# A change to a kernel

A Trainium2 kernel in Tile for eight cores. Each change is traced through the code before it is run; then its result is given, and at the end why.

## The reference

~~~python
import math
import jax, jax.numpy as jnp
from jax import lax
import numpy as np
D_MODEL = 2048
BATCH = 1
SEQ = 1024
DEPTH = 1
HEAD_DIM = 64
N_Q_HEADS = D_MODEL // 128
N_KV_HEADS = 4
Q_PER_KV = N_Q_HEADS // N_KV_HEADS
ATTN_W = N_Q_HEADS * HEAD_DIM
KV_W = N_KV_HEADS * HEAD_DIM
WINDOW = 128
BLOCK = 128
SSM_W = D_MODEL // 2
GROUP = 16
N_GROUPS = SSM_W // GROUP
STATE = 64
IN_SIZES = (ATTN_W, KV_W, KV_W, ATTN_W, SSM_W, SSM_W, D_MODEL, D_MODEL)
IN_W = sum(IN_SIZES)
NORM_EPS = 1e-6
kernel_name = "hybrid_swa_sink_s5_gated_merge"
def rms_norm(x, w):
    xf = x.astype(jnp.float32)
    y = xf * lax.rsqrt(jnp.mean(xf * xf, axis=-1, keepdims=True) + NORM_EPS)
    return (y * w.astype(jnp.float32)).astype(x.dtype)
def sliding_window_attention(q, k, v, sinks):
    b, l = q.shape[0], q.shape[1]
    nb = l // BLOCK
    qb = q.reshape(b, nb, BLOCK, N_KV_HEADS, Q_PER_KV, HEAD_DIM)
    kb = k.reshape(b, nb, BLOCK, N_KV_HEADS, HEAD_DIM)
    vb = v.reshape(b, nb, BLOCK, N_KV_HEADS, HEAD_DIM)
    k_prev = jnp.concatenate([jnp.zeros_like(kb[:, :1]), kb[:, :-1]], axis=1)
    v_prev = jnp.concatenate([jnp.zeros_like(vb[:, :1]), vb[:, :-1]], axis=1)
    kk = jnp.concatenate([k_prev, kb], axis=2)
    vv = jnp.concatenate([v_prev, vb], axis=2)
    scale = 1.0 / math.sqrt(HEAD_DIM)
    scores = jnp.einsum('bnqgrd,bnsgd->bngrqs', qb, kk).astype(jnp.float32) * scale
    q_loc = jnp.arange(BLOCK)[:, None] + BLOCK
    k_loc = jnp.arange(2 * BLOCK)[None, :]
    diff = q_loc - k_loc
    k_abs = (jnp.arange(nb)[:, None, None] - 1) * BLOCK + k_loc[None]
    valid = (diff >= 0)[None] & (diff < WINDOW)[None] & (k_abs >= 0)
    scores = jnp.where(valid[None, :, None, None], scores, -1e30)
    sink = jnp.broadcast_to(
        sinks.astype(jnp.float32).reshape(1, 1, N_KV_HEADS, Q_PER_KV, 1, 1),
        scores.shape[:-1] + (1,))
    probs = jax.nn.softmax(jnp.concatenate([scores, sink], axis=-1), axis=-1)[..., :-1]
    out = jnp.einsum('bngrqs,bnsgd->bnqgrd', probs.astype(v.dtype), vv)
    return out.reshape(b, l, ATTN_W)
def s5_ssm(u, A_re, A_im, log_dt, B_re, B_im, C_re, C_im, D_skip):
    dt = jnp.exp(log_dt)[:, None]
    mag = jnp.exp(dt * A_re)
    ab_re = mag * jnp.cos(dt * A_im)
    ab_im = mag * jnp.sin(dt * A_im)
    num_re = ab_re - 1.0
    num_im = ab_im
    den = A_re * A_re + A_im * A_im
    cf_re = (num_re * A_re + num_im * A_im) / den
    cf_im = (num_im * A_re - num_re * A_im) / den
    bu_re = jnp.einsum('blgh,gph->blgp', u, B_re)
    bu_im = jnp.einsum('blgh,gph->blgp', u, B_im)
    b_re = cf_re * bu_re - cf_im * bu_im
    b_im = cf_re * bu_im + cf_im * bu_re
    a_re = jnp.broadcast_to(ab_re, b_re.shape)
    a_im = jnp.broadcast_to(ab_im, b_im.shape)
    def combine(e1, e2):
        a1r, a1i, b1r, b1i = e1
        a2r, a2i, b2r, b2i = e2
        return (a2r * a1r - a2i * a1i,
                a2r * a1i + a2i * a1r,
                a2r * b1r - a2i * b1i + b2r,
                a2r * b1i + a2i * b1r + b2i)
    _, _, s_re, s_im = lax.associative_scan(combine, (a_re, a_im, b_re, b_im), axis=1)
    y = (jnp.einsum('blgp,ghp->blgh', s_re, C_re)
         - jnp.einsum('blgp,ghp->blgh', s_im, C_im)
         + D_skip * u)
    return y
def setup_float32(seed: int = 0) -> dict:
    key = jax.random.key(0)
    ks = jax.random.split(key, 20)
    f32 = jnp.float32
    n = jnp.arange(STATE, dtype=f32)
    x = jax.random.normal(ks[0], (BATCH, SEQ, D_MODEL), f32)
    norm_w = 1.0 + 0.02 * jax.random.normal(ks[1], (D_MODEL,), f32)
    w_in = jax.random.normal(ks[2], (D_MODEL, IN_W), f32) * D_MODEL ** -0.5
    q_norm_w = 1.0 + 0.02 * jax.random.normal(ks[3], (HEAD_DIM,), f32)
    k_norm_w = 1.0 + 0.02 * jax.random.normal(ks[4], (HEAD_DIM,), f32)
    sinks = jax.random.normal(ks[5], (N_Q_HEADS,), f32)
    w_attn_proj = jax.random.normal(ks[6], (ATTN_W, D_MODEL), f32) * ATTN_W ** -0.5
    A_re = -0.5 + 0.01 * jax.random.normal(ks[7], (N_GROUPS, STATE), f32)
    A_im = math.pi * n[None, :] + 0.01 * jax.random.normal(ks[8], (N_GROUPS, STATE), f32)
    log_dt = jax.random.uniform(ks[9], (N_GROUPS,), f32, math.log(1e-3), math.log(1e-1))
    b_scale = (2.0 * GROUP) ** -0.5
    B_re = jax.random.normal(ks[10], (N_GROUPS, STATE, GROUP), f32) * b_scale
    B_im = jax.random.normal(ks[11], (N_GROUPS, STATE, GROUP), f32) * b_scale
    c_scale = (2.0 * STATE) ** -0.5
    C_re = jax.random.normal(ks[12], (N_GROUPS, GROUP, STATE), f32) * c_scale
    C_im = jax.random.normal(ks[13], (N_GROUPS, GROUP, STATE), f32) * c_scale
    D_skip = jax.random.normal(ks[14], (N_GROUPS, GROUP), f32)
    w_glu = jax.random.normal(ks[15], (SSM_W, 2 * SSM_W), f32) * SSM_W ** -0.5
    b_glu = 0.01 * jax.random.normal(ks[16], (2 * SSM_W,), f32)
    w_ssm_proj = jax.random.normal(ks[17], (SSM_W, D_MODEL), f32) * SSM_W ** -0.5
    w_out = jax.random.normal(ks[18], (D_MODEL, D_MODEL), f32) * D_MODEL ** -0.5
    return {"x": x, "norm_w": norm_w, "w_in": w_in, "q_norm_w": q_norm_w,
            "k_norm_w": k_norm_w, "sinks": sinks, "w_attn_proj": w_attn_proj,
            "A_re": A_re, "A_im": A_im, "log_dt": log_dt, "B_re": B_re, "B_im": B_im,
            "C_re": C_re, "C_im": C_im, "D_skip": D_skip, "w_glu": w_glu,
            "b_glu": b_glu, "w_ssm_proj": w_ssm_proj, "w_out": w_out}
def reference_float32(x, norm_w, w_in, q_norm_w, k_norm_w, sinks, w_attn_proj, A_re, A_im,
              log_dt, B_re, B_im, C_re, C_im, D_skip, w_glu, b_glu, w_ssm_proj, w_out):
    b, l, _ = x.shape
    split_pts = list(np.cumsum(IN_SIZES)[:-1])
    f32 = jnp.float32
    for _layer in range(DEPTH):
        h = rms_norm(x, norm_w)
        proj = h @ w_in
        q, k, v, a_gate, u, z, g_a, g_s = jnp.split(proj, split_pts, axis=-1)
        q = rms_norm(q.reshape(b, l, N_Q_HEADS, HEAD_DIM), q_norm_w)
        k = rms_norm(k.reshape(b, l, N_KV_HEADS, HEAD_DIM), k_norm_w)
        v = v.reshape(b, l, N_KV_HEADS, HEAD_DIM)
        attn = sliding_window_attention(q, k, v, sinks)
        y_a = (attn * jax.nn.silu(a_gate)) @ w_attn_proj
        u_g = u.reshape(b, l, N_GROUPS, GROUP).astype(f32)
        y_ssm = s5_ssm(u_g, A_re.astype(f32), A_im.astype(f32), log_dt.astype(f32),
                       B_re.astype(f32), B_im.astype(f32), C_re.astype(f32),
                       C_im.astype(f32), D_skip.astype(f32))
        y_ssm = jax.nn.gelu(y_ssm.reshape(b, l, SSM_W)).astype(x.dtype)
        glu_a, glu_b = jnp.split(y_ssm @ w_glu + b_glu, 2, axis=-1)
        y_s = (glu_a * jax.nn.sigmoid(glu_b) * jax.nn.silu(z)) @ w_ssm_proj
        merged = jax.nn.sigmoid(g_a) * y_a + jax.nn.sigmoid(g_s) * y_s
        x = x + merged @ w_out
    return x
_drawn_inputs = setup_float32
def setup_float32(seed=0):
    import zlib
    import numpy as np
    out = dict(_drawn_inputs(seed))
    spreads = {}
    factors = {'norm_w': 8.0,
     'q_norm_w': 8.0,
     'k_norm_w': 8.0,
     'sinks': 120.986,
     'A_re': 64.0,
     'A_im': 64.0,
     'log_dt': 64.0,
     'B_re': 64.0,
     'B_im': 64.0,
     'C_re': 64.0,
     'C_im': 64.0,
     'b_glu': 56.206}
    for name, (base, spread) in spreads.items():
        noise = np.random.default_rng([zlib.crc32(name.encode()), seed]).standard_normal(out[name].shape)
        drawn = base * np.exp(spread * noise) if base else spread * noise
        out[name] = __import__('jax').numpy.asarray(drawn.astype(out[name].dtype))
    for name, factor in factors.items():
        out[name] = (out[name] * factor).astype(out[name].dtype)
    return out
def setup_inputs():
    return {k: jnp.asarray(v).astype(jnp.bfloat16) for k, v in setup_float32(0).items()}
def reference(**inputs):
    out = reference_float32(**{k: v.astype(jnp.float32) for k, v in inputs.items()})
    return jax.tree.map(lambda v: v.astype(jnp.bfloat16), out)
~~~

## The kernel

This version passes the check below. Parts that the changes do not touch are left out, as marked.

~~~python
import math
from concourse import mybir
import concourse.bass as bass
from concourse.replica_groups import PhysicalAddress, get_dma_mask_from_physical, logical_to_physical_core_id
BF = mybir.dt.bfloat16
F32 = mybir.dt.float32
AF = mybir.ActivationFunctionType
ALU = mybir.AluOpType
AX = mybir.AxisListType
MAGIC = 12582912.0
TURN = 6.283185
PIECES = [(0, 2), (2, 2), (4, 4), (8, 4), (12, 4)]
GROUPS = [list(range(8))]
SEGS = [(0, 256), (256, 256), (512, 256), (768, 128), (896, 128)]
def input_shard_spec():
    r = ("core_a", "core_b", "hbm")
    return {
        "A_re": (r, None), "A_im": (r, None), "log_dt": (r,),
        "B_re": (r, None, None), "B_im": (r, None, None),
        "C_re": (r, None, None), "C_im": (r, None, None),
        "D_skip": (r, None), "sinks": (r,),
        "w_attn_proj": (None, r), "w_ssm_proj": (None, r),
    }
def kernel(tc, ins, outs):
    nc = tc.nc
    V, A, G, T = nc.vector, nc.scalar, nc.gpsimd, nc.tensor
# ... lines 27 to 33 left out
    def chip(arm):
        first = arm.logical - arm.logical % 8
        return arm.logical % 8, [logical_to_physical_core_id(first + r, arm.node_id_4, trn_type="TRN2") for r in range(8)]
    def engines(a, b):
        return bin(get_dma_mask_from_physical(a, b)).count("1")
    def after(dma, inst):
        tc.add_manual_dep(dma.ins, inst.ins.name, mybir.DependencyInfo(
            mybir.DependencyClass.Sync, mybir.DependencyReason.DATA), reason="load order")
    from contextlib import ExitStack
    with ExitStack() as st:
        st.enter_context(nc.allow_non_contiguous_dma(reason="small parameter loads"))
        st.enter_context(nc.allow_low_precision(reason="bf16 operands"))
        cst = st.enter_context(tc.sbuf_pool(name="cst", bufs=1))
# ... lines 47 to 49 left out
        def R(kb, shape, dt, name):
            return reg.tile(shape, dt, name=name, offset=int(kb * 1024))
        ps = st.enter_context(tc.psum_pool(name="ps", bufs=1))
        def bank(tag, shape=(128, 512), dt=F32):
            return ps.tile(list(shape), dt, name=tag, tag=tag, bufs={"mm": 2, "aux": 3, "att": 3}[tag])
        ET = mybir.EngineType
# ... lines 56 to 62 left out
        def load_w(name, off, kb, n=128):
            t = R(kb, [128, 16, n], BF, name)
            d = nc.sync.dma_start(out=t[:], in_=w_in[:, :, bass.ds(pid * n + off, n)])
            return t, d
        wu, _ = load_w("wu", 2560, 32)
        a8 = cst.tile([8, 2, 64], BF, name="a8")
        A.dma_start(out=a8[:, 0], in_=ins["A_re"][:, :])
        A.dma_start(out=a8[:, 1], in_=ins["A_im"][:, :])
        ldt = cst.tile([128, 8], BF, name="ldt")
        A.dma_start(out=ldt[:], in_=ins["log_dt"][:].unsqueeze(0).to_broadcast([128, 8]))
        nw16 = cst.tile([16, 128], BF, name="nw16")
        A.dma_start(out=nw16[:], in_=ins["norm_w"].rearrange("(k p) -> k p", p=128))
        cl = cst.tile([128, 2, 2, 64], BF, name="cl")
        for i, nm in enumerate(("C_re", "C_im")):
            nc.sync.dma_start(out=cl[:, i, 0], in_=ins[nm].rearrange("g h p -> (g h) p"))
        dsk8 = cst.tile([8, 16], BF, name="dsk8")
        nc.sync.dma_start(out=dsk8[:], in_=ins["D_skip"][:, :])
        kqw = cst.tile([128, 2, 64], BF, name="kqw")
        snk = cst.tile([128, 2], BF, name="snk")
# ... lines 82 to 84 left out
        idf = cst.tile([128, 128], F32, name="idf")
        G.memset(idf[:], 1.0)
        G.affine_select(out=idf[:], in_=idf[:], pattern=[[-1, 128]], compare_op=ALU.is_equal, fill=0.0, base=0, channel_multiplier=1)
        idb = cst.tile([128, 128], BF, name="idb")
        hp = tc.manual_schedule(engines={ET.DVE, ET.PE, ET.Pool, ET.Activation})
        hp.__enter__()
        V.tensor_copy(idb[:], idf[:])
        bri = cst.tile([128, 2, 8, 16], BF, name="bri")
        for i, nm in enumerate(("B_re", "B_im")):
            for hf in range(2):
                G.dma_start(out=bri[64 * hf:64 * hf + 64, i], in_=ins[nm].rearrange("g p h -> p g h"))
        mhalf = cst.tile([128, 8], F32, name="mhalf")
        V.memset(mhalf[:], -0.5)
        NT = 17
        ntab = cst.tile([128, NT], F32, name="ntab")
        G.iota(ntab[:, 0:9], pattern=[[1, 9]], base=0, channel_multiplier=0, allow_small_or_imprecise_dtypes=True)
        G.iota(ntab[:, 9:17], pattern=[[-1, 8]], base=7, channel_multiplier=0, allow_small_or_imprecise_dtypes=True)
        ctab = cst.tile([128, 128], F32, name="ctab")
        G.iota(ctab[:], pattern=[[1, 128]], base=0, channel_multiplier=0, allow_small_or_imprecise_dtypes=True)
        ph = cst.tile([128, 4], F32, name="ph")
        V.memset(ph[0:64, 0:1], 0.25)
        V.memset(ph[64:128, 0:1], 0.0)
        V.memset(ph[0:64, 1:2], 0.5)
        V.memset(ph[64:128, 1:2], 0.25)
        V.memset(ph[0:64, 2:3], 1.0)
        V.memset(ph[64:128, 2:3], -1.0)
        V.memset(ph[:, 3:4], 0.25 * TURN)
        ss = cst.tile([128, 2], F32, name="ss")
        rs = cst.tile([128, 1], F32, name="rs")
        dtb = cst.tile([128, 8], F32, name="dtb")
        r8 = cst.tile([8, 2, 2, 64], BF, name="r8")
        prm = cst.tile([128, 2, 8], F32, name="prm")
        ZT = cst.tile([128, 2, 8], F32, name="ZT")
        dg = cst.tile([128, 128], BF, name="dg")
        nwf = cst.tile([128, 16], F32, name="nwf")
        junk = R(88, [128, 2048], BF, "junk")
        hm = [R(160 + k0 / 4, [128, n, 128], BF, f"hm{k0}") for k0, n in PIECES]
        hT = [R(2 * k0, [128, 8, n, 128], BF, f"hT{k0}") for k0, n in PIECES]
        at = {k0 + i: (j, i) for j, (k0, n) in enumerate(PIECES) for i in range(n)}
        def H(k, r0, r1=None):
            j, i = at[k]
            return hT[j][:, r0, i] if r1 is None else hT[j][:, r0:r1, i]
        kT = R(124, [128, 8, 128], BF, "kT")
        vb = big.tile([128, 8, 64], BF, name="vb")
        xcm = tc.collective(replica_groups=GROUPS, shared_outs=[t[:] for t in hT] + [kT[:], vb[:]], sems=len(PIECES) + 2)
        xcc = xcm.__enter__()
        A.activation(out=dtb[:], in_=ldt[:], func=AF.Exp)
        V.tensor_copy(r8[:], a8[:].unsqueeze(2).to_broadcast([8, 2, 2, 64]))
        pp = bank("aux", [128, 2, 8], BF)
        for j in range(2):
            T.transpose(pp[:, j], r8[:, j].rearrange("p a d -> p (a d)"), idb[0:8, 0:8])
        pn = bank("aux", [128, 16], BF)
        T.transpose(pn[:], nw16[:], idb[0:16, 0:16])
        V.tensor_copy(prm[:], pp[:])
        V.tensor_tensor(out=ZT[:], in0=prm[:], in1=dtb[:].unsqueeze(1).to_broadcast([128, 2, 8]), op=ALU.mult)
        V.tensor_copy(nwf[:], pn[:])
        V.scalar_tensor_tensor(out=junk[:, 0:1024], in0=xs[:, 0:1024], scalar=1.0, in1=xs[:, 0:1024], op0=ALU.mult, op1=ALU.mult, accum_out=ss[:, 0:1])
        A.activation(out=junk[:, 1024:2048], in_=xs[:, 1024:2048], func=AF.Square, accum_out=ss[:, 1:2])
        V.tensor_tensor(out=rs[:], in0=ss[:, 0:1], in1=ss[:, 1:2], op=ALU.add)
        V.tensor_scalar(rs[:], rs[:], 1.0 / 2048, 1e-6, ALU.mult, ALU.add)
        G.tensor_tensor(out=rs[:], in0=rs[:], in1=mhalf[:, 0:1], op=ALU.pow)
        Z, TH = ZT[:, 0], ZT[:, 1]
        def frac(t, tmp):
            V.tensor_scalar(tmp, t, MAGIC, MAGIC, ALU.add, ALU.subtract)
            V.tensor_tensor(out=t, in0=t, in1=tmp, op=ALU.subtract)
        t88 = cst.tile([128, 8], F32, name="t88")
        V.tensor_scalar(TH, TH, 1.0 / (2 * math.pi), None, ALU.mult)
        frac(TH, t88[:])
        thb = TH.unsqueeze(2).to_broadcast([128, 8, NT])
        ntb = ntab[:].unsqueeze(1).to_broadcast([128, 8, NT])
        NA = 16 * NT + 24
# ... lines 156 to 161 left out
        rc = R(86, [128, 8, NT], F32, "rc")
        mag = R(86.75, [128, 8, NT], F32, "mag")
        V.tensor_tensor(out=zn[:], in0=Z.unsqueeze(2).to_broadcast([128, 8, NT]), in1=ntb, op=ALU.mult)
        A.activation(out=tn[:], in_=zn[:], func=AF.Tanh, scale=0.5)
        XYa = ang[:, 0:16 * NT].rearrange("p (x g n) -> p x g n", x=2, g=8)
        V.tensor_tensor(out=nth[:], in0=thb, in1=ntb, op=ALU.mult)
        V.tensor_scalar(dg[:], idf[:], rs[:, 0:1], None, ALU.mult)
        hp4 = []
        for j in range(4):
            p = bank(("att", "aux")[j % 2], [128, 4, 128])
            hp4.append(p)
            for i in range(4):
                k = 4 * j + i
                mx0 = T.matmul(p[:, i], lhsT=xs[:, 128 * k:128 * k + 128], rhs=dg[:], start=True, stop=True)
            if j == 3:
                wqkv = R(36, [128, 16, 192], BF, "wqkv")
                nc.sync.dma_start(out=wqkv[:, 0:8, 0:128], in_=w_in[:, 0:8, bass.ds(pid * 128, 128)])
                after(nc.sync.dma_start(out=wqkv[:, 8:16, 0:128], in_=w_in[:, 8:16, bass.ds(pid * 128, 128)]), mx0)
            for m, (k0, n) in enumerate(PIECES):
                if k0 // 4 != j:
                    continue
                if j % 2 == 0:
                    V.tensor_tensor(out=hm[m][:], in0=p[:, k0 % 4:k0 % 4 + n], in1=nwf[:, k0:k0 + n].unsqueeze(2).to_broadcast([128, n, 128]), op=ALU.mult)
                else:
                    for i in range(n):
                        A.activation(out=hm[m][:, i], in_=p[:, i], func=AF.Copy, scale=nwf[:, k0 + i:k0 + i + 1])
        dsin = cst.tile([128, 1], F32, name="dsin")
        A.activation(out=dsin[:], in_=ph[:, 1:2], func=AF.Sin)
        warm = bank("aux")
        for i in range(6):
            T.matmul(warm[:], lhsT=idb[:], rhs=xs[:, 0:512], start=True, stop=True)
        for i in range(2):
            V.tensor_scalar(XYa[:, i], nth[:], ph[:, i:i + 1], None, ALU.add)
        misc = ang[:, 16 * NT:].rearrange("p (a g) -> p a g", a=3)
        V.tensor_scalar(misc[:, 0], TH, 0.25, None, ALU.add)
        V.tensor_copy(misc[:, 1], TH)
        V.tensor_scalar(misc[:, 2], TH, 0.5, None, ALU.mult)
        frac(ang[:], angt[:])
        mask = cst.tile([128, 256], BF, name="mask")
        incs = [xcc.remote_dma_broadcast_einops(hT[j][:], hm[j][:], remote_sem=xcc.sems[j], repeat="R p k t -> S p R k t") for j in range(len(PIECES))]
        G.memset(mask[:], 0.0)
        G.affine_select(out=mask[:], in_=mask[:], pattern=[[-1, 256]], compare_op=ALU.is_ge, fill=-1e30, base=128, channel_multiplier=1)
        G.affine_select(out=mask[:], in_=mask[:], pattern=[[1, 256]], compare_op=ALU.is_gt, fill=-1e30, base=0, channel_multiplier=-1)
        V.tensor_copy(cl[:, :, 1], cl[:, :, 0])
        pc = bank("aux", [128, 2, 128], BF)
        for i in range(2):
            T.transpose(pc[:, i], cl[:, i].rearrange("p a d -> p (a d)"), idb[:])
        cri = R(94.25, [128, 2, 8, 16], F32, "cri")
        V.tensor_scalar(cri[:].rearrange("p i g h -> p (i g h)"), pc[:].rearrange("p i m -> p (i m)"), ph[:, 2:3], None, ALU.mult)
        d8 = cst.tile([8, 8, 16], BF, name="d8")
        V.tensor_copy(d8[:], dsk8[:].unsqueeze(1).to_broadcast([8, 8, 16]))
        pd = bank("aux", [128, 8], BF)
        T.transpose(pd[:], d8[:].rearrange("p t h -> p (t h)"), idb[0:8, 0:8])
        dsk = cst.tile([128, 8], BF, name="dsk")
        V.tensor_copy(dsk[:], pd[:])
        V.tensor_scalar(rc[:], tn[:], -1.0, 1.0, ALU.mult, ALU.add)
        V.reciprocal(out=rc[:], in_=rc[:])
        psi = cst.tile([128, 8], F32, name="psi")
        V.tensor_scalar(psi[:], TH, 8.0, None, ALU.mult)
        frac(psi[:], t88[:])
        V.tensor_scalar(psi[:], psi[:], ph[:, 2:3], None, ALU.mult)
        V.scalar_tensor_tensor(out=mag[:], in0=tn[:], scalar=1.0, in1=rc[:], op0=ALU.add, op1=ALU.mult)
        A.activation(out=sn[:], in_=ang[:], func=AF.Sin, scale=TURN)
        em1 = cst.tile([128, 8], F32, name="em1")
        V.scalar_tensor_tensor(out=em1[:], in0=tn[:, :, 1], scalar=2.0, in1=rc[:, :, 1], op0=ALU.mult, op1=ALU.mult)
        sm = sn[:, 16 * NT:].rearrange("p (a g) -> p a g", a=3)
        XY = R(92, [128, 2, 8, NT], F32, "XY")
        V.tensor_tensor(out=XY[:], in0=sn[:, 0:16 * NT].rearrange("p (x g n) -> p x g n", x=2, g=8),
                        in1=mag[:].unsqueeze(1).to_broadcast([128, 2, 8, NT]), op=ALU.mult)
        nr = cst.tile([128, 2, 8], F32, name="nr")
        na = cst.tile([128, 2, 8], F32, name="na")
        den = cst.tile([128, 8], F32, name="den")
        cf = cst.tile([128, 2, 8], F32, name="cf")
        V.tensor_tensor(out=nr[:, 0], in0=em1[:], in1=sm[:, 0], op=ALU.mult)
        V.tensor_tensor(out=na[:, 0], in0=sm[:, 2], in1=sm[:, 2], op=ALU.mult)
        V.scalar_tensor_tensor(out=nr[:, 0], in0=na[:, 0], scalar=-2.0, in1=nr[:, 0], op0=ALU.mult, op1=ALU.add)
        V.tensor_tensor(out=nr[:, 1], in0=mag[:, :, 1], in1=sm[:, 1], op=ALU.mult)
        V.tensor_tensor(out=na[:], in0=prm[:], in1=prm[:], op=ALU.mult)
        V.tensor_tensor(out=den[:], in0=na[:, 0], in1=na[:, 1], op=ALU.add)
        V.reciprocal(out=den[:], in_=den[:])
        V.tensor_tensor(out=na[:], in0=nr[:], in1=prm[:], op=ALU.mult)
        V.tensor_tensor(out=cf[:, 0], in0=na[:, 0], in1=na[:, 1], op=ALU.add)
        V.tensor_tensor(out=na[:, 0], in0=nr[:, 1], in1=prm[:, 0], op=ALU.mult)
        V.tensor_tensor(out=na[:, 1], in0=nr[:, 0], in1=prm[:, 1], op=ALU.mult)
        V.tensor_tensor(out=cf[:, 1], in0=na[:, 0], in1=na[:, 1], op=ALU.subtract)
        V.tensor_tensor(out=cf[:], in0=cf[:], in1=den[:].unsqueeze(1).to_broadcast([128, 2, 8]), op=ALU.mult)
        cfb = cf[:].unsqueeze(3).to_broadcast([128, 2, 8, 8])
        XP = R(93.25, [128, 4, 8, 8], F32, "XP")
        Xd, Yd = XY[:, 0, :, 9:17], XY[:, 1, :, 9:17]
        V.tensor_tensor(out=XP[:, 0:2], in0=XY[:, :, :, 9:17], in1=cfb, op=ALU.mult)
        V.tensor_tensor(out=XP[:, 0], in0=XP[:, 0], in1=XP[:, 1], op=ALU.add)
        V.tensor_tensor(out=XP[:, 2], in0=Yd, in1=cf[:, 0].unsqueeze(2).to_broadcast([128, 8, 8]), op=ALU.mult)
        V.tensor_tensor(out=XP[:, 3], in0=Xd, in1=cf[:, 1].unsqueeze(2).to_broadcast([128, 8, 8]), op=ALU.mult)
        V.tensor_tensor(out=XP[:, 2], in0=XP[:, 2], in1=XP[:, 3], op=ALU.subtract)
        WT = R(164, [128, 8, 9, 16], BF, "WT")
        V.memset(WT[:, :, 8], 0.0)
        wt2 = R(112, [128, 2, 8, 128], F32, "wt2")
        for i in range(2):
            V.tensor_tensor(out=wt2[:, i].rearrange("p g (n h) -> p g n h", h=16),
                            in0=XP[:, 2 * i].unsqueeze(3).to_broadcast([128, 8, 8, 16]),
                            in1=bri[:, i].unsqueeze(2).to_broadcast([128, 8, 8, 16]), op=ALU.mult)
        V.tensor_tensor(out=WT[:, :, 0:8].rearrange("p g n h -> p g (n h)"), in0=wt2[:, 0], in1=wt2[:, 1], op=ALU.add)
        rot = R(128, [128, 2, 1024], F32, "rot")
        rtmp = R(136, [128, 1024], F32, "rtmp")
        for g in range(8):
            A.activation(out=rot[:, 1, 128 * g:128 * g + 128], in_=ctab[:], func=AF.Copy, scale=psi[:, g:g + 1])
        frac(rot[:, 1], rtmp[:])
        A.activation(out=rot[:, 0], in_=rot[:, 1], func=AF.Abs)
        A.activation(out=rot[:, 1], in_=rot[:, 1], func=AF.Sin, scale=TURN)
        A.activation(out=rot[:, 0], in_=rot[:, 0], func=AF.Sin, scale=-TURN, bias=ph[:, 3:4])
        kw = cst.tile([128, 64], F32, name="kw")
        snkf = cst.tile([128, 2], F32, name="snkf")
        swp = cst.tile([128, 128], BF, name="swp")
        V.tensor_tensor(out=kw[:], in0=kqw[:, 0], in1=kqw[:, 1], op=ALU.mult)
        V.tensor_copy(snkf[:], snk[:])
        V.tensor_copy(swp[:, 0:64], idb[:, 64:128])
        V.tensor_copy(swp[:, 64:128], idb[:, 0:64])
        V0 = R(155.5, [128, 8, 9, 16], BF, "V0")
        vt2 = R(144, [128, 2, 8, 144], F32, "vt2")
        def v0_part(i):
            if i < 2:
                G.tensor_tensor(out=vt2[:, i].rearrange("p g (n h) -> p g n h", h=16),
                                in0=XY[:, i, :, 0:9].unsqueeze(3).to_broadcast([128, 8, 9, 16]),
                                in1=cri[:, i].unsqueeze(2).to_broadcast([128, 8, 9, 16]), op=ALU.mult)
            else:
                G.tensor_tensor(out=V0[:].rearrange("p g n h -> p g (n h)"), in0=vt2[:, 0], in1=vt2[:, 1], op=ALU.add)
        for j in range(len(PIECES)):
            xcc.wait_inc(xcc.sems[j], incs[j], acquire=[hT[j][:]])
            if j < 3:
                v0_part(j)
        hp.__exit__(None, None, None)
        pu = [bank("mm") for _ in range(2)]
        pqs, hls = {}, {}
        for i in range(3):
            pqs[i] = bank("att", [128, 2, 192])
        def q_piece(k0, n, parts=(0, 1, 2)):
            for i in parts:
                for b in range(2):
                    for k in range(k0, k0 + n):
                        T.matmul(pqs[i][:, b, 0:128], lhsT=H(k, 2 * i + b), rhs=wqkv[:, k, 0:128],
                                 start=(k == 0 and b == 0), stop=(k == 15 and b == 1))
        for j, (k0, n) in enumerate(PIECES):
            for hf in range(2):
                for k in range(k0, k0 + n):
                    mu = T.matmul(pu[hf][:], lhsT=wu[:, k], rhs=H(k, 4 * hf, 4 * hf + 4), start=(k == 0), stop=(k == 15))
            if j == 0:
                gate = mu
            if j < 2:
                q_piece(k0, n)
            elif j == 2:
                q_piece(4, 4, (0, 1))
            elif j == 3:
                q_piece(4, 4, (2,))
                q_piece(8, 4, (0,))
        after(nc.sync.dma_start(out=wqkv[:, :, 128:192], in_=w_in[:, :, bass.ds(quad * 64 + odd * 256 + 1024, 64)]), gate)
        wa, d = load_w("wa", 1536, 48)
        after(d, gate)
        wz, d = load_w("wz", 3584, 44)
        after(d, gate)
        wg = R(68, [128, 8, 2, 128], BF, "wg")
        for i in range(2):
            d = nc.sync.dma_start(out=wg[:, :, i], in_=w_glu[:, :, bass.ds(pid * 128 + 1024 * i, 128)])
            after(d, gate)
        bglu = cst.tile([128, 2], BF, name="bglu")
        for i in range(2):
            nc.sync.dma_start(out=bglu[:, i:i + 1], in_=ins["b_glu"][:].unsqueeze(1)[bass.ds(pid * 128 + 1024 * i, 128), :])
        wga, d = load_w("wga", 4608, 52, 256)
        after(d, gate)
        wgs, d = load_w("wgs", 6656, 60, 256)
        after(d, gate)
        wap = R(72, [128, 8, 256], BF, "wap")
        after(nc.sync.dma_start(out=wap[:], in_=w_ap), gate)
        wsp = R(76, [128, 8, 256], BF, "wsp")
        after(nc.sync.dma_start(out=wsp[:], in_=w_sp), gate)
        m8 = R(144, [128, 8, 128], F32, "m8")
        qT = R(116, [128, 8, 4, 128], BF, "qT")
        kTs = R(126, [128, 8, 128], BF, "kTs")
        ks = R(106, [128, 8, 2, 64], BF, "ks")
        vs = R(110, [128, 8, 64], BF, "vs")
        hls = {}
        def q_last():
            pqs[3] = bank("att", [128, 2, 192])
            for b in range(2):
                for k in range(16):
                    T.matmul(pqs[3][:, b, 0:128], lhsT=H(k, 6 + b), rhs=wqkv[:, k, 0:128], start=(k == 0), stop=(k == 15))
        def kv_part(i):
            for b in range(2):
                for k in range(16):
                    T.matmul(pqs[i][:, b, 128:192], lhsT=H(k, 2 * i + b), rhs=wqkv[:, k, 128:192], start=(k == 0), stop=(k == 15))
        def norm(i):
# ... lines 352 to 355 left out
            rq = wk.tile([128, 2, 3], F32, name="rq", tag="rq")
# ... lines 357 to 372 left out
        def t_q(i):
            p = bank("att", [128, 2, 4, 128], BF)
            for j in range(2):
                for e in range(2):
                    for s in range(2):
                        T.transpose(p[:, j, 2 * e + s], hls[i][:, j, e, s].rearrange("p a d -> p (a d)"), idb[:])
            if i % 2 == 0:
                V.tensor_copy(qT[:, 2 * i:2 * i + 2], p[:])
            else:
                A.activation(out=qT[:, 2 * i:2 * i + 2], in_=p[:], func=AF.Copy)
        def swap_kv():
            p = bank("att", [128, 8, 128], BF)
            for b in range(8):
                T.transpose(p[:, b], ks[:, b].rearrange("p a d -> p (a d)"), idb[:])
            A.activation(out=kTs[:, 0:4], in_=p[:, 0:4], func=AF.Copy)
            V.tensor_copy(kTs[:, 4:8], p[:, 4:8])
            for arm in tc.SwitchCoreId([ET.Pool], n=256):
# ... lines 390 to 392 left out
                for p in (first, first + 1):
                    to = PhysicalAddress.from_phys(phys[p], node_id=arm.node_id_4)
                    xcc.remote_dma(dst[:], src[:], remote_sem=xcc.sems[len(PIECES) + sem], pid=to.pnc, routing_id=to.rid,
                                  dma_engine_mask=get_dma_mask_from_physical(phys[rank], phys[p]))
                for i, t in enumerate((kT, vb)):
                    xcc.wait_inc(xcc.sems[len(PIECES) + i], engines(phys[first + i], phys[rank]), acquire=[t[:]])
            xcm.__exit__(None, None, None)
        sa = big.tile([128, 1024], BF, name="sa")
        zs = big.tile([128, 1024], BF, name="zs")
        mg = {}
        def silu2(s, hf):
            def done(p):
                t = wk.tile([128, 512], BF, name="ta", tag="gt", bufs=4)
                A.activation(out=t[:], in_=p[:], func=AF.Tanh, scale=0.5)
                V.scalar_tensor_tensor(out=s[:, 512 * hf:512 * hf + 512], in0=t[:], scalar=1.0, in1=p[:], op0=ALU.add, op1=ALU.mult)
            return done
        def gate_of(hf, i, m, f):
            def done(p):
                g = R(36 + 4 * hf + 2 * i + m, [128, 512], BF, f"mg{hf}{i}{m}")
                A.activation(out=g[:], in_=p[:], func=AF.Tanh, scale=0.5)
                V.tensor_scalar(g[:], g[:], f, f, ALU.mult, ALU.add)
                mg[hf, i, m] = g
            return done
        units = [(wa, 0, h, silu2(sa, h)) for h in range(2)] + [(wz, 0, h, silu2(zs, h)) for h in range(2)]
        for h in range(2):
            units += [((wga, wgs)[i], 128 * m, h, gate_of(h, i, m, (0.5, 0.125)[i])) for i in range(2) for m in range(2)]
        def filler():
            for w, c0, hf, done in units:
                p = bank("mm")
                for k in range(16):
                    T.matmul(p[:], lhsT=w[:, k, c0:c0 + 128], rhs=H(k, 4 * hf, 4 * hf + 4), start=(k == 0), stop=(k == 15))
                    if k == 15:
                        done(p)
                    yield
        fl = filler()
        done_f = [0]
        def F(n):
            done_f[0] += n
            for _ in range(n):
                next(fl)
        uT = R(160, [128, 1024], BF, "uT")
        ub = R(157.75, [128, 8, 8, 16], BF, "ub")
        U = R(175, [128, 8, 128], BF, "U")
        WS = R(168, [128, 8, 192], BF, "WS")
        def ssm_a0():
            V.tensor_copy(uT[:, 0:512], pu[0][:])
            V.tensor_copy(uT[:, 512:1024], pu[1][:])
        def ssm_ws():
            pw = bank("aux", [128, 8, 128], BF)
            for g in range(8):
                T.transpose(pw[:, g], WT[:, g, 0:8].rearrange("p n h -> p (n h)"), idb[:])
            A.activation(out=WS[:, :, 0:128], in_=pw[:], func=AF.Copy)
            V.tensor_copy(WS[:, :, 128:192], pw[:, :, 0:64])
        def ssm_a():
            ptc = bank("aux", [128, 8, 128], BF)
            uv = uT[:].rearrange("p (c t) -> p t c", t=8)
            for t in range(8):
                T.transpose(ptc[:, t], uv[:, t], idb[:])
            for i in range(2):
                src = ptc[:, 4 * i:4 * i + 4].rearrange("p t (g h) -> p t g h", g=8)
                dst = ub[:, :, 4 * i:4 * i + 4].rearrange("p g t h -> p t g h")
                if i == 0:
                    V.tensor_copy(dst, src)
                else:
                    A.activation(out=dst, in_=src, func=AF.Copy)
        def ssm_b():
            pt = bank("aux", [128, 8, 128], BF)
            for g in range(8):
                T.transpose(pt[:, g], ub[:, g].rearrange("p t h -> p (t h)"), idb[:])
            V.tensor_copy(U[:, 0:4], pt[:, 0:4])
            A.activation(out=U[:, 4:8], in_=pt[:, 4:8], func=AF.Copy)
# ... lines 464 to 472 left out
        TP = R(173, [128, 8, 128], BF, "TP")
        def ssm_c(g4):
            sl = slice(512 * g4, 512 * g4 + 512)
            for sw, (dst, tab) in enumerate(((w1, 0), (w2, 1))):
                p = bank("aux")
                for i in range(4):
                    g = 4 * g4 + i
                    T.matmul(p[:, 128 * i:128 * i + 128], lhsT=WS[:, g, 64 * sw:64 * sw + 128], rhs=U[:, g], start=True, stop=True)
                V.tensor_tensor(out=dst[:, sl], in0=p[:], in1=rot[:, tab, sl], op=ALU.mult)
            V.tensor_tensor(out=w1[:, sl], in0=w1[:, sl], in1=w2[:, sl], op=ALU.add)
            V.tensor_tensor_scan(rr[:, sl], m8[:].rearrange("p g c -> p (g c)")[:, sl], w1[:, sl], 0.0, ALU.mult, ALU.add)
            A.activation(out=rrb[:, sl], in_=rr[:, sl], func=AF.Copy)
        def ssm_d(g4):
            sl = slice(512 * g4, 512 * g4 + 512)
            gs4 = slice(4 * g4, 4 * g4 + 4)
            p = bank("aux")
            G.tensor_tensor(out=d1[:, sl], in0=rr[:, sl], in1=rot[:, 0, sl], op=ALU.mult)
            T.matmul(p[:], lhsT=swp[:], rhs=rrb[:, sl], start=True, stop=True)
            V.tensor_tensor(out=d2[:, sl], in0=p[:], in1=rot[:, 1, sl], op=ALU.mult)
            V.tensor_tensor(out=sp[:, gs4, 1:128], in0=d1[:].rearrange("p (g c) -> p g c", g=8)[:, gs4, 0:127],
                            in1=d2[:].rearrange("p (g c) -> p g c", g=8)[:, gs4, 0:127], op=ALU.subtract)
        def ssm_tp():
            for g4 in range(2):
                p = bank("aux", [128, 4, 128])
                T.matmul(p[:], lhsT=idb[:], rhs=DD[:, 4 * g4:4 * g4 + 4], start=True, stop=False)
                for m in range(4):
                    for i in range(4):
# ... lines 500 to 508 left out
        def ssm_e():
            for g4 in range(2):
                p = bank("aux", [128, 4, 8, 16])
                for i in range(4):
                    g = 4 * g4 + i
                    T.matmul(p[:, i].rearrange("p t h -> p (t h)"), lhsT=U[:, g], rhs=TP[:, g], start=True, stop=False)
                    T.matmul(p[:, i].rearrange("p t h -> p (t h)"), lhsT=sp[:, g], rhs=V0[:, g, 1:9].rearrange("p n h -> p (n h)"), start=False, stop=True)
                A.activation(out=yt[:, :, 4 * g4:4 * g4 + 4].rearrange("p t g h -> p g t h"), in_=p[:], func=AF.Gelu_apprx_tanh)
        def gather(dsts, srcs):
            with tc.collective(replica_groups=GROUPS, shared_outs=[t[:] for t in dsts], sems=len(dsts)) as cc:
                incs = [cc.remote_dma_broadcast_einops(d[:], s, remote_sem=cc.sems[i], repeat="R p f -> S p R f") for i, (d, s) in enumerate(zip(dsts, srcs))]
                for i, d in enumerate(dsts):
                    cc.wait_inc(cc.sems[i], incs[i], acquire=[d[:]])
        yG = [R(80 + 8 * h, [128, 8, 512], BF, f"yG{h}") for h in range(2)]
        def ssm_f():
            py = bank("aux", [128, 8, 128], BF)
            for t in range(8):
                T.transpose(py[:, t], yt[:, t].rearrange("p g h -> p (g h)"), idb[:])
            for hf in range(2):
                dst = ys[:, 512 * hf:512 * hf + 512].rearrange("p (c t) -> p t c", t=8)
                src = py[:, :, 64 * hf:64 * hf + 64]
                if hf == 0:
                    V.tensor_copy(dst, src)
                else:
                    A.activation(out=dst, in_=src, func=AF.Copy)
            gather(yG, [ys[:, 0:512], ys[:, 512:1024]])
        gated = big.tile([128, 1024], BF, name="gated")
        Ps, PTs = {}, {}
        wgates = []
        def scores(gr):
            pS = []
            mx = wk.tile([128, 2, 2], F32, name="mx", tag="mx")
            for j in range(2):
                b = 2 * gr + j
                s0 = 128 if b == 0 else 0
                p = bank("att", [128, 2, 256])
                for e in range(2):
                    for s in range(2):
# ... lines 547 to 554 left out
            nm = wk.tile([128, 2, 2], F32, name="nm", tag="nm")
            sb = snkf[:].unsqueeze(1).to_broadcast([128, 2, 2])
            V.tensor_tensor(out=nm[:], in0=mx[:], in1=sb, op=ALU.max)
            es = wk.tile([128, 2, 2], F32, name="es", tag="es")
            V.tensor_tensor(out=es[:], in0=sb, in1=nm[:], op=ALU.subtract)
            V.tensor_scalar(nm[:], nm[:], -1.0, None, ALU.mult)
            P = R(106 + 2 * (gr % 2), [128, 2, 2, 256], BF, f"P{gr}")
            dn = wk.tile([128, 2, 2], F32, name="dn", tag="dn")
# ... lines 563 to 571 left out
            V.reciprocal(out=dn[:], in_=dn[:])
            V.tensor_scalar(dn[:], dn[:], 0.5, None, ALU.mult)
            for j in range(2):
                for e in range(2):
                    V.tensor_scalar(P[:, j, e], P[:, j, e], dn[:, j, e:e + 1], None, ALU.mult)
            Ps[gr] = P
        def t_p(gr):
            for j in range(2):
                b = 2 * gr + j
                pT = bank("aux", [128, 2, 2, 128], BF)
                k0 = 1 if b == 0 else 0
                for e in range(2):
                    for kk in range(k0, 2):
                        T.transpose(pT[:, e, kk], Ps[gr][:, j, e, 128 * kk:128 * kk + 128], idb[:])
                PT = R(110 + j, [128, 2, 2, 128], BF, f"PT{b}")
                if j == 0:
                    A.activation(out=PT[:, :, k0:2], in_=pT[:, :, k0:2], func=AF.Copy)
                else:
                    V.tensor_copy(PT[:, :, k0:2], pT[:, :, k0:2])
                PTs[b] = PT
        def pv(gr):
            po = bank("aux", [128, 2, 128])
            for j in range(2):
                b = 2 * gr + j
                k0 = 1 if b == 0 else 0
                for e in range(2):
                    for kk in range(k0, 2):
                        T.matmul(po[64 * e:64 * e + 64, j], lhsT=vb[:, b - 1 + kk], rhs=PTs[b][:, e, kk], start=(kk == k0), stop=(kk == 1))
            V.tensor_tensor(out=gated[:, 256 * gr:256 * gr + 256], in0=po[:].rearrange("p a b -> p (a b)"), in1=sa[:, 256 * gr:256 * gr + 256], op=ALU.mult)
        aG = [R(96 + 8 * h, [128, 8, 512], BF, f"aG{h}") for h in range(2)]
        bgf = cst.tile([128, 2], F32, name="bgf")
        gl = big.tile([128, 1024], BF, name="gl")
        gG = [R(112 + 8 * h, [128, 8, 512], BF, f"gG{h}") for h in range(2)]
        g1 = [R(160 + 2 * h, [128, 512], F32, f"g1{h}") for h in range(2)]
        def glu(hf):
            sl = slice(512 * hf, 512 * hf + 512)
            pb, pa = bank("att"), bank("aux")
            for i, p in ((1, pb), (0, pa)):
                for k in range(8):
                    T.matmul(p[:], lhsT=wg[:, k, i], rhs=yG[hf][:, k], start=(k == 0), stop=(k == 7))
            t = wk.tile([128, 512], BF, name="tb", tag="gt", bufs=4)
            A.activation(out=t[:], in_=pb[:], func=AF.Tanh, scale=0.5, bias=bgf[:, 1:2])
            V.scalar_tensor_tensor(out=g1[hf][:], in0=pa[:], scalar=bgf[:, 0:1], in1=zs[:, sl], op0=ALU.add, op1=ALU.mult)
            V.scalar_tensor_tensor(out=gl[:, sl], in0=t[:], scalar=1.0, in1=g1[hf][:], op0=ALU.add, op1=ALU.mult)
        mE = {h: [R(168 + 4 * h + 2 * m, [128, 8, 128], BF, f"me{h}{m}") for m in range(2)] for h in range(2)}
        def branch_a(hf):
            pas = [bank("att") for m in range(2)]
            for m in range(2):
                for k in range(8):
                    T.matmul(pas[m][:], lhsT=wap[:, k, 128 * m:128 * m + 128], rhs=aG[hf][:, k], start=(k == 0), stop=(k == 7))
            return pas
        def branch_s(hf, m, pas, cc, sem):
            mt = R(160 + 4 * hf + 2 * m, [128, 4, 2, 128], BF, f"mt{hf}{m}")
            pb = bank("aux")
            for k in range(8):
                T.matmul(pb[:], lhsT=wsp[:, k, 128 * m:128 * m + 128], rhs=gG[hf][:, k], start=(k == 0), stop=(k == 7))
            t1 = wk.tile([128, 512], BF, name="t1", tag="gt", bufs=4)
            t2 = wk.tile([128, 512], BF, name="t2", tag="gt", bufs=4)
            V.tensor_tensor(out=t1[:], in0=pas[m][:], in1=mg[hf, 0, m][:], op=ALU.mult)
            V.tensor_tensor(out=t2[:], in0=pb[:], in1=mg[hf, 1, m][:], op=ALU.mult)
            b4 = lambda t: t[:].rearrange("p (b f) -> p b f", b=4).unsqueeze(2).to_broadcast([128, 4, 2, 128])
            V.tensor_tensor(out=mt[:], in0=b4(t1), in1=b4(t2), op=ALU.add)
            return cc.remote_dma_broadcast_einops(mE[hf][m][:], mt[:].rearrange("p b w f -> p (b w) f"), remote_sem=sem, rearrange="R p S f -> S p R f")
        def output(hf, c0, n):
            p = bank("aux")
            for m in range(2):
                for r in range(8):
                    T.matmul(p[:, 0:n], lhsT=mE[hf][m][:, r], rhs=wo[:, 2 * r + m, c0:c0 + n], start=(m == 0 and r == 0), stop=(m == 1 and r == 7))
            ot = R(177 + 3 * hf + c0 / 512, [128, n], BF, f"ot{hf}{c0}")
            V.tensor_tensor(out=ot[:], in0=p[:, 0:n], in1=xo[:, hf, c0:c0 + n], op=ALU.add)
            return ot
        def store(hf, c0, n, oG):
            nc.sync.dma_start(out=out[512 * hf:512 * hf + 512, 2 * c0:2 * c0 + 2 * n].rearrange("(b p) c -> p b c", p=128),
                              in_=oG[:].rearrange("p (b w) c -> p b (w c)", w=2))
        ssm_a0()
        q_piece(8, 4, (1, 2))
        G.tensor_copy(m8[:], mag[:, :, 8:9].to_broadcast([128, 8, 128]))
        G.memset(m8[:, :, 0:1], 0.0)
        G.memset(sp[:, :, 0:1], 0.0)
        DD = R(171, [128, 8, 128], BF, "DD")
        G.tensor_tensor(out=DD[:], in0=idb[:].unsqueeze(1).to_broadcast([128, 8, 128]), in1=dsk[:].unsqueeze(2).to_broadcast([128, 8, 128]), op=ALU.mult)
        ssm_ws()
        ssm_a()
        q_piece(12, 4)
        kv_part(0)
        norm(0)
        ssm_b()
        kv_part(1)
        norm(1)
        F(4)
        ssm_c(0)
        kv_part(2)
        norm(2)
        q_last()
        F(4)
        ssm_c(1)
        kv_part(3)
        norm(3)
        F(12)
        t_q(0)
        F(4)
        t_q(1)
        F(8)
        ssm_d(0)
        ssm_tp()
# ... lines 677 to 705 left out
        after(V.tensor_copy(bgf[:, 0:1], bglu[:, 0:1]), wgates[3])
        after(V.tensor_scalar(bgf[:, 1:2], bglu[:, 1:2], 0.5, None, ALU.mult), wgates[3])
        wo = R(128, [128, 16, 1024], BF, "wo")
        for i, (c0, n) in enumerate(SEGS):
# ... lines 710 to 722 left out
        F(max(20, 128 - done_f[0]))
        with tc.collective(replica_groups=GROUPS, shared_outs=[t[:] for t in mE[0]], sems=2) as cc:
            pas = branch_a(0)
            incs = [branch_s(0, m, pas, cc, cc.sems[m]) for m in range(2)]
            for m in range(2):
                cc.wait_inc(cc.sems[m], incs[m], acquire=[mE[0][m][:]])
        F(192 - done_f[0])
        chunks = [(hf, c0, n) for hf in range(2) for c0, n in SEGS]
        NC = len(chunks)
        oGs = [R(16 * hf + c0 / 64, [128, 8, n], BF, f"oG{hf}{c0}") for hf, c0, n in chunks]
        ots = []
        with tc.collective(replica_groups=GROUPS, shared_outs=[t[:] for t in mE[1] + oGs], sems=2 + NC) as cc:
            def to_rank0(idx):
                for arm in tc.SwitchCoreId([ET.Pool, ET.SP], n=256):
                    rank, phys = chip(arm)
                    to = PhysicalAddress.from_phys(phys[0], node_id=arm.node_id_4)
                    inc = sum(engines(p, phys[0]) for p in phys)
                    for i in idx:
                        cc.remote_dma(oGs[i][:, rank], ots[i][:], remote_sem=cc.sems[2 + i], pid=to.pnc, routing_id=to.rid,
                                      dma_engine_mask=get_dma_mask_from_physical(phys[rank], phys[0]))
                        if rank == 0:
                            cc.wait_inc(cc.sems[2 + i], inc, acquire=[oGs[i][:]])
                            store(*chunks[i], oGs[i])
            for i in range(2):
                ots.append(output(*chunks[i]))
            to_rank0([0, 1])
            pas = branch_a(1)
            incs = [branch_s(1, m, pas, cc, cc.sems[m]) for m in range(2)]
            for m in range(2):
                cc.wait_inc(cc.sems[m], incs[m], acquire=[mE[1][m][:]])
            for i in range(2, NC):
                ots.append(output(*chunks[i]))
            to_rank0(range(2, NC))
~~~

## The check

Each version is built for the chip and then run in the instruction-level simulator with its race detector on. The run must end, and the outputs must be finite and agree with the reference within bounds. A version can fail by a data race, a semaphore race, a deadlock, NaN or inf, wrong values, a read of memory that it has not written, or a refusal by the build. The simulator fills memory that was never written with NaN and refuses most reads of bytes that still belong to an earlier tile. Tile gives a tile its slot at its first write; tiles of one tag take their slots in the order in which the code first writes them, while other ready work may be reordered; a deadlock over slots is found when the kernel is built.

## Change 1, to the kernel above

~~~diff
--- before.py
+++ after.py
@@ -188,7 +188,7 @@
         dsin = cst.tile([128, 1], F32, name="dsin")
         A.activation(out=dsin[:], in_=ph[:, 1:2], func=AF.Sin)
         warm = bank("aux")
-        for i in range(6):
+        for i in range(5):
             T.matmul(warm[:], lhsT=idb[:], rhs=xs[:, 0:512], start=True, stop=True)
         for i in range(2):
             V.tensor_scalar(XYa[:, i], nth[:], ph[:, i:i + 1], None, ALU.add)
@@ -203,17 +203,8 @@
         G.affine_select(out=mask[:], in_=mask[:], pattern=[[-1, 256]], compare_op=ALU.is_ge, fill=-1e30, base=128, channel_multiplier=1)
         G.affine_select(out=mask[:], in_=mask[:], pattern=[[1, 256]], compare_op=ALU.is_gt, fill=-1e30, base=0, channel_multiplier=-1)
         V.tensor_copy(cl[:, :, 1], cl[:, :, 0])
-        pc = bank("aux", [128, 2, 128], BF)
-        for i in range(2):
-            T.transpose(pc[:, i], cl[:, i].rearrange("p a d -> p (a d)"), idb[:])
-        cri = R(94.25, [128, 2, 8, 16], F32, "cri")
-        V.tensor_scalar(cri[:].rearrange("p i g h -> p (i g h)"), pc[:].rearrange("p i m -> p (i m)"), ph[:, 2:3], None, ALU.mult)
         d8 = cst.tile([8, 8, 16], BF, name="d8")
         V.tensor_copy(d8[:], dsk8[:].unsqueeze(1).to_broadcast([8, 8, 16]))
-        pd = bank("aux", [128, 8], BF)
-        T.transpose(pd[:], d8[:].rearrange("p t h -> p (t h)"), idb[0:8, 0:8])
-        dsk = cst.tile([128, 8], BF, name="dsk")
-        V.tensor_copy(dsk[:], pd[:])
         V.tensor_scalar(rc[:], tn[:], -1.0, 1.0, ALU.mult, ALU.add)
         V.reciprocal(out=rc[:], in_=rc[:])
         psi = cst.tile([128, 8], F32, name="psi")
@@ -221,9 +212,26 @@
         frac(psi[:], t88[:])
         V.tensor_scalar(psi[:], psi[:], ph[:, 2:3], None, ALU.mult)
         V.scalar_tensor_tensor(out=mag[:], in0=tn[:], scalar=1.0, in1=rc[:], op0=ALU.add, op1=ALU.mult)
+        xcc.wait_inc(xcc.sems[0], incs[0], acquire=[hT[0][:]])
+        pu = [bank("mm") for _ in range(2)]
+        def u_piece(k0, n):
+            for hf in range(2):
+                for k in range(k0, k0 + n):
+                    m = T.matmul(pu[hf][:], lhsT=wu[:, k], rhs=H(k, 4 * hf, 4 * hf + 4), start=(k == 0), stop=(k == 15))
+            return m
+        gate = u_piece(*PIECES[0])
+        pc = bank("aux", [128, 2, 128], BF)
+        for i in range(2):
+            T.transpose(pc[:, i], cl[:, i].rearrange("p a d -> p (a d)"), idb[:])
+        pd = bank("aux", [128, 8], BF)
+        T.transpose(pd[:], d8[:].rearrange("p t h -> p (t h)"), idb[0:8, 0:8])
         A.activation(out=sn[:], in_=ang[:], func=AF.Sin, scale=TURN)
         em1 = cst.tile([128, 8], F32, name="em1")
         V.scalar_tensor_tensor(out=em1[:], in0=tn[:, :, 1], scalar=2.0, in1=rc[:, :, 1], op0=ALU.mult, op1=ALU.mult)
+        cri = R(94.25, [128, 2, 8, 16], F32, "cri")
+        V.tensor_scalar(cri[:].rearrange("p i g h -> p (i g h)"), pc[:].rearrange("p i m -> p (i m)"), ph[:, 2:3], None, ALU.mult)
+        dsk = cst.tile([128, 8], BF, name="dsk")
+        V.tensor_copy(dsk[:], pd[:])
         sm = sn[:, 16 * NT:].rearrange("p (a g) -> p a g", a=3)
         XY = R(92, [128, 2, 8, NT], F32, "XY")
         V.tensor_tensor(out=XY[:], in0=sn[:, 0:16 * NT].rearrange("p (x g n) -> p x g n", x=2, g=8),
@@ -285,12 +293,11 @@
                                 in1=cri[:, i].unsqueeze(2).to_broadcast([128, 8, 9, 16]), op=ALU.mult)
             else:
                 G.tensor_tensor(out=V0[:].rearrange("p g n h -> p g (n h)"), in0=vt2[:, 0], in1=vt2[:, 1], op=ALU.add)
-        for j in range(len(PIECES)):
+        for j in range(1, len(PIECES)):
             xcc.wait_inc(xcc.sems[j], incs[j], acquire=[hT[j][:]])
-            if j < 3:
-                v0_part(j)
+            if j < 4:
+                v0_part(j - 1)
         hp.__exit__(None, None, None)
-        pu = [bank("mm") for _ in range(2)]
         pqs, hls = {}, {}
         for i in range(3):
             pqs[i] = bank("att", [128, 2, 192])
@@ -301,18 +308,15 @@
                         T.matmul(pqs[i][:, b, 0:128], lhsT=H(k, 2 * i + b), rhs=wqkv[:, k, 0:128],
                                  start=(k == 0 and b == 0), stop=(k == 15 and b == 1))
         for j, (k0, n) in enumerate(PIECES):
-            for hf in range(2):
-                for k in range(k0, k0 + n):
-                    mu = T.matmul(pu[hf][:], lhsT=wu[:, k], rhs=H(k, 4 * hf, 4 * hf + 4), start=(k == 0), stop=(k == 15))
-            if j == 0:
-                gate = mu
+            if j:
+                u_piece(k0, n)
             if j < 2:
                 q_piece(k0, n)
             elif j == 2:
                 q_piece(4, 4, (0, 1))
             elif j == 3:
                 q_piece(4, 4, (2,))
-                q_piece(8, 4, (0,))
+                q_piece(8, 4)
         after(nc.sync.dma_start(out=wqkv[:, :, 128:192], in_=w_in[:, :, bass.ds(quad * 64 + odd * 256 + 1024, 64)]), gate)
         wa, d = load_w("wa", 1536, 48)
         after(d, gate)
~~~

### Trace

1. The hunks, in order.
 - Hunk 1: the `warm` loop makes 5 matmuls instead of 6 (tag "aux", no reader printed).
 - Hunk 2: removes the early `pc` transposes, the `cri` write, the `pd` transpose and the `dsk` write.
 - Hunk 3: inserts `xcc.wait_inc(xcc.sems[0], ...)`, allocates `pu` (tag "mm", two banks), defines `u_piece`, runs piece 0, puts the `pc`/`pd` transposes after it, and moves `cri` and `dsk` behind `em1`.
 - Hunk 4: waits for pieces 1 to 4 only, with `v0_part(j - 1)` for j < 4; the old `pu` allocation goes.
 - Hunk 5: the piece loop calls `u_piece` for j > 0, and at j == 3 calls `q_piece(8, 4)` with default parts (0, 1, 2) instead of `(0,)`.

2. Hunk 1. Each `warm` matmul has `start=True, stop=True` on the same bank, so five passes leave the same bytes as six. `idb` and `xs` are operands already used above. Closed.

3. Tag "aux", three slots. First writes in order: `pp`, `pn`, `hp4[1]`, `hp4[3]`, `warm`, `pc`, `pd`. Can `pd` wait on a tile whose reader sits behind it? With three slots `pd` can take the slot of `hp4[3]`, whose readers are the A copies into `hm`, issued earlier, or that of `warm`, which has no reader. `pc` can take that of `hp4[1]`, likewise read earlier by A. None of these releases depends on V work behind `cri`, so there is no slot cycle.

4. Moved `cri` and `dsk`. `cri` still writes R(94.25), 2*8*16*4 = 1024 bytes, 94.25 to 95.25 KiB. `XY` is 2*8*17*4 = 1088 bytes from 92 KiB, ending below 93.25; `XP` is 1024 bytes, ending at 94.25. No overlap. First reader of `cri` is `v0_part(0)`, after it in the text; first reader of `dsk` is the `DD` product, far later. Operands are V reading one PSUM input with an SBUF pointer scalar, which is legal.

5. The early wait. Could Pool's wait on `sems[0]` block the sends it needs? The `incs` list issues the broadcasts of all five pieces before it, in text and in Pool's manual order. Every `hm` piece was written by V or A from `p`, before any work that depends on `hT`. So every core sends without needing another core's `hT`. PE then waits for `hT[0]`, V's `cri` waits for PE, and Pool's `v0_part(0)` waits for V. That chain runs one way. The mask selects on Pool lie between the sends and the wait and need nothing from PE. No cycle.

6. Waits in hunk 4. The trips are j = 1, 2, 3, 4 on `sems[1]` to `sems[4]`; `sems[0]` was waited for once, with the same `incs[0]` and the same acquire. `v0_part` runs with 0, 1, 2: two products, then the sum. At j = 4 there is only the wait. Each semaphore has one wait, as before.

7. `pu`. The two "mm" banks are first written by `u_piece(0, 2)`: k = 0 has `start=True`, k = 1 adds. `wu` comes from its own load, tracked by tile. Pieces 1 to 4 add k = 2..3, 4..7, 8..11, 12..15, with stop at k = 15. Each k occurs once per half. The groups stay open longer, but the two halves have separate banks, and no other "mm" tile is written until `filler`, after `ssm_a0` has read `pu`. `gate` is the last matmul of piece 0, the same instruction as the old `mu` at j == 0. Closed.

8. Hunk 5, `q_piece`. Which k does each `pqs[i]` receive over the whole text? Inside the loop:
 - j = 0: k 0..1 for parts 0, 1, 2.
 - j = 1: k 2..3 for parts 0, 1, 2.
 - j = 2: k 4..7 for parts 0, 1.
 - j = 3: k 4..7 for part 2, then k 8..11 for parts 0, 1, 2 (before: part 0 only).
 After the loop, the tail of the kernel has, in no hunk of the diff:
 `ssm_a0()` and then `q_piece(8, 4, (1, 2))`, and later `q_piece(12, 4)`.
 Is that call still live? The diff's last hunk ends near `load_w("wa"...)`, so the call stands unchanged. Part 0 receives k 0..15 once. Parts 1 and 2 receive k 8..11 twice.

9. Does anything reset or overwrite between the two? `start=(k == 0 and b == 0)` is False for k = 8..11, so both passes are matmuls without `first_mm`. By the Trainium skill's PSUM page, such a matmul adds where the written bit is set. The b = 1 half, whose own k = 0 lacks `start`, overwrites on cleared bits at k = 0 and has set bits by k = 8. So `pqs[1]` and `pqs[2]` hold the sum over k plus the sum over k = 8..11 again. All of it is on PE in order on owned banks, hence no race and no unwritten read.

10. Does normalisation hide it? `norm` is partly left out, but the reference divides q by its RMS, which removes only a common factor. Doubling 4 of 16 contraction chunks changes the direction: cosine about 1.25 / sqrt(1.75) = 0.945, an error near a third of the norm. Parts 1 and 2 are blocks 2 to 5, sequence rows 256 to 767, so half the rows.

11. Does it reach the output above tolerance? `q_norm_w` and `k_norm_w` are scaled by 8 each, so scores have a spread near 64 and the shift is about 20. The softmax is close to one-hot, so the chosen keys change in many rows. The gate and v come from `norm_w` scaled by 8, so `y_a` is a large part of `merged`. `log_dt` times 64 makes dt vanish, so the state term does not swamp it. The difference should be large and finite.

12. Forecast: the early wait and the moved transposes close by steps 3 to 7. The one certain fault is the repeated k = 8..11 for parts 1 and 2 in step 8. It occurs on every schedule, raises no error, and gives finite, wrong query vectors on all cores.

Verdict before the run: it gives wrong values (chance of passing: 3 in 100).

### Result

The version gave wrong values.

~~~text
AssertionError: relative error 5.715043e-01 > 2e-2
assert 0.5715043479402336 < 0.02
~~~

## Trying a fix

Step 8 found it: `q_piece(8, 4)` in the loop and the unchanged `q_piece(8, 4, (1, 2))` add k = 8..11 twice into `pqs[1]` and `pqs[2]`. That explains relative error 5.715043e-01 against the bound 2e-2. The tail call is surplus, so the change's earlier accumulation stays.

~~~diff
--- before.py
+++ after.py
@@ -649,5 +649,4 @@
                               in_=oG[:].rearrange("p (b w) c -> p b (w c)", w=2))
         ssm_a0()
-        q_piece(8, 4, (1, 2))
         G.tensor_copy(m8[:], mag[:, :, 8:9].to_broadcast([128, 8, 128]))
         G.memset(m8[:, :, 0:1], 0.0)
~~~

Each of parts 0, 1 and 2 now receives k = 0..15 once, with k = 12..15 added by the remaining `q_piece(12, 4)`. The deletion adds no tile, wait or space. A second numerical fault behind the large error, or a race from the early wait for `hT[0]`, remains possible, but the printed operands, address ranges and semaphore counts show neither. Chance of passing: 93 in 100.

The patched version passed the check.

The run confirms the deletion: each part of `pqs` now receives every k once, and the check passes (the patched version was not run on a chip). The patch cures the fault, adds no order and gives up nothing of the change, since the earlier accumulation at `j == 3` stays. Putting `(0,)` back in the loop's call would also mend the sum, but would take back that part of the change.

## Why change 1 failed

The Trainium skill's PSUM page gives the deciding rule: a matmul without `first_mm` adds where the written bit is set, whichever call issued it. Before the change, the loop's `q_piece(8, 4, (0,))` and the later call split the three parts between them, so each got its products once. A chip would add the same products twice by that rule, so it would be wrong too (not run).

The trace in hindsight. The forecast was right, by the real cause. Step 8 decided it: it kept the untouched later call in view, and step 9 showed that nothing resets the sum. Step 5 is false at "Pool's wait on `sems[0]`": as a wait that holds Pool it does not exist, since `wait_inc` executes nothing by default and this core's later accesses of `hT[0]` wait. The rest of its chain is true: `v0_part(0)` does wait for V, which writes `XY` and `cri`. Its finding of no cycle stands. The patched version keeps the early wait, the moved transposes and the five `warm` matmuls, so its pass settles those doubts for the check. Steps 10 and 11 leaned on `norm` and `scores`, partly left out, and their cosine and score shift are estimates; the message gives only the total error.

To carry over. When a change alters the parts or the k range that a call of an accumulating matmul helper covers, list every matmul into the same sums in the whole kernel, and check that each sum receives each k exactly once.
